# A change to a kernel

A Trainium2 kernel in Tile for eight cores. Each change is traced through the code before it is run; then its result is given, and at the end why.

## The inputs

From the reference program:

~~~python
D_MODEL = 2048
BATCH = 1
SEQ = 256
DEPTH = 1
ATTN_HEADS = 8
HEAD_DIM = 128
ATTN_WIDTH = ATTN_HEADS * HEAD_DIM
CONV_WIDTH = D_MODEL // 2
CONV_K = 3
MOBA_BLOCK = 256
MOBA_TOP_K = 3
QUERY_CHUNK = 64
D_FF = 4 * D_MODEL
PLE_DIM = 256
RMS_EPS = 1e-6
IN_SIZES = (ATTN_WIDTH, ATTN_WIDTH, ATTN_WIDTH, CONV_WIDTH, CONV_WIDTH, CONV_WIDTH, D_MODEL, D_MODEL)
IN_COLS = sum(IN_SIZES)
kernel_name = 'hybrid_moba_shortconv_block'
_drawn_inputs = setup_float32
def setup_float32(seed: int = 0) -> dict:
    key = jax.random.key(0)
    ks = jax.random.split(key, 16)
    f32 = jnp.float32
    def nrm(k, shape, scale):
        return jax.random.normal(k, shape, f32) * scale
    def gain(k, shape):
        return 1.0 + 0.05 * jax.random.normal(k, shape, f32)
    return {
        'x': nrm(ks[0], (BATCH, SEQ, D_MODEL), 1.0),
        'p': nrm(ks[1], (DEPTH, BATCH, SEQ, PLE_DIM), 1.0),
        'g_mix': gain(ks[2], (DEPTH, D_MODEL)),
        'w_in': nrm(ks[3], (DEPTH, D_MODEL, IN_COLS), D_MODEL ** -0.5),
        'g_q': gain(ks[4], (DEPTH, HEAD_DIM)),
        'g_k': gain(ks[5], (DEPTH, HEAD_DIM)),
        'w_conv': nrm(ks[6], (DEPTH, CONV_K, CONV_WIDTH), CONV_K ** -0.5),
        'w_attn_out': nrm(ks[7], (DEPTH, ATTN_WIDTH, D_MODEL), ATTN_WIDTH ** -0.5),
        'w_conv_out': nrm(ks[8], (DEPTH, CONV_WIDTH, D_MODEL), CONV_WIDTH ** -0.5),
        'w_o': nrm(ks[9], (DEPTH, D_MODEL, D_MODEL), D_MODEL ** -0.5),
        'g_mlp': gain(ks[10], (DEPTH, D_MODEL)),
        'w_up': nrm(ks[11], (DEPTH, D_MODEL, D_FF), D_MODEL ** -0.5),
        'w_down': nrm(ks[12], (DEPTH, D_FF, D_MODEL), D_FF ** -0.5),
        'g_ple': gain(ks[13], (DEPTH, D_MODEL)),
        'w_ple_gate': nrm(ks[14], (DEPTH, D_MODEL, D_MODEL), D_MODEL ** -0.5),
        'w_ple_proj': nrm(ks[15], (DEPTH, PLE_DIM, D_MODEL), PLE_DIM ** -0.5),
    }
def setup_float32(seed=0):
    import zlib
    import numpy as np
    out = dict(_drawn_inputs(seed))
    spreads = {}
    factors = {'g_q': 8.0, 'g_k': 8.0, 'g_ple': 23.076}
    for name, (base, spread) in spreads.items():
        noise = np.random.default_rng([zlib.crc32(name.encode()), seed]).standard_normal(out[name].shape)
        drawn = base * np.exp(spread * noise) if base else spread * noise
        out[name] = __import__('jax').numpy.asarray(drawn.astype(out[name].dtype))
    for name, factor in factors.items():
        out[name] = (out[name] * factor).astype(out[name].dtype)
    return out
def setup_inputs():
    return {k: jnp.asarray(v).astype(jnp.bfloat16) for k, v in setup_float32(0).items()}
~~~

## The kernel

This version passes the check below.

~~~python
import concourse.bass as bass
from concourse import mybir
BF = mybir.dt.bfloat16
F32 = mybir.dt.float32
ALU = mybir.AluOpType
ACTF = mybir.ActivationFunctionType
AX = mybir.AxisListType
G = [list(range(8))]
A8 = ("core_a", "core_b", "hbm")
EPS = 1e-6
NEG = -1e30
def input_shard_spec():
    return {
        "w_attn_out": (None, None, A8),
        "w_conv_out": (None, None, A8),
        "w_o": (None, None, A8),
        "w_up": (None, None, A8),
        "w_down": (None, A8, None),
        "w_ple_gate": (None, None, A8),
        "w_ple_proj": (None, None, A8),
        "w_conv": (None, None, A8),
        "g_mlp": (None, A8),
        "g_ple": (None, A8),
    }
def kernel(tc, ins, outs):
    nc = tc.nc
    out = outs[0]
    pid = nc.sync.partition_id()
    pid_a = nc.scalar.partition_id()
    V, S, P, T = nc.vector, nc.scalar, nc.gpsimd, nc.tensor
    SYNC = mybir.DependencyInfo(mybir.DependencyClass.Sync, mybir.DependencyReason.DATA)
    with tc.sbuf_pool(name="w", bufs=1) as wp, tc.sbuf_pool(name="ar", bufs=1) as ar, tc.sbuf_pool(name="sb", bufs=1) as sb, tc.psum_pool(name="ps", bufs=6) as ps, tc.psum_pool(name="pt", bufs=2) as pt:
        uid = [0]
        def tl(shape, dt=F32, pool=sb, tag=None):
            uid[0] += 1
            kw = {"tag": tag} if tag else {}
            return pool.tile(shape, dt, name=f"t{uid[0]}", **kw)
        def at_(off, shape, dt=F32):
            uid[0] += 1
            return ar.tile(shape, dt, name=f"a{uid[0]}", offset=off)
        def mmp(shape, dt=F32):
            uid[0] += 1
            return ps.tile(shape, dt, name=f"m{uid[0]}", tag="mm")
        def smp(shape, dt=F32):
            uid[0] += 1
            return pt.tile(shape, dt, name=f"s{uid[0]}", tag="sm")
        idf = tl([128, 128])
        P.memset(idf[:], 0.0)
        P.affine_select(out=idf[:], in_=idf[:], compare_op=ALU.not_equal, fill=1.0, base=0, pattern=[[-1, 128]], channel_multiplier=1)
        idb = tl([128, 128], BF)
        P.tensor_copy(out=idb[:], in_=idf[:])
        mask = tl([128, 384])
        P.memset(mask[:], 0.0)
        for o in (0, 256):
            P.affine_select(out=mask[:, o:o + 128], in_=mask[:, o:o + 128], compare_op=ALU.is_ge, fill=NEG, base=0, pattern=[[-1, 128]], channel_multiplier=1)
        inv128 = tl([128, 128], BF)
        P.memset(inv128[:], 1.0 / 128)
        epsc = tl([128, 1])
        P.memset(epsc[:], EPS)
        mhalf = tl([128, 2])
        P.memset(mhalf[:], -0.5)
        onec = tl([128, 2], BF)
        P.memset(onec[:], 1.0)
        loads = []
        def load(dst, src, gated=True, eng=None):
            d = (eng or nc.sync).dma_start(out=dst, in_=src)
            if gated:
                if len(loads) >= 2:
                    tc.add_manual_dep(d.ins, loads[-2].ins.name, SYNC, reason="pace")
                loads.append(d)
            return d
        xt = at_(40 * 1024, [128, 2, 2048], BF)
        xv = ins["x"][0].rearrange("(t p) c -> p t c", p=128)
        for q in range(4):
            load(xt[:, :, 512 * q:512 * q + 512], xv[:, :, 512 * q:512 * q + 512], gated=False)
        gr = tl([32, 128], BF)
        P.memset(gr[:], 0.0)
        load(gr[0:16, :], ins["g_mix"][0].rearrange("(k p) -> k p", p=128), False, S)
        load(gr[16:18, :], ins["g_mlp"][0].rearrange("(k p) -> k p", p=128), False, S)
        load(gr[18:20, :], ins["g_ple"][0].rearrange("(k p) -> k p", p=128), False, S)
        load(gr[20:21, :], ins["g_q"][:, :], False, S)
        load(gr[21:22, :], ins["g_k"][:, :], False, S)
        load(gr[22:25, :], ins["w_conv"][0], False, S)
        wz = {}
        def load_z(nm, base, off, w):
            wz[nm] = at_(off * 1024, [128, 16, w], BF)
            load(wz[nm][:], ins["w_in"][0, :, bass.ds(pid * w + base, w)].rearrange("(k p) c -> p k c", p=128))
        for i, nm in enumerate(("q", "k", "v")):
            load_z(nm, 1024 * i, 4 * i, 128)
        xo = tl([128, 2, 256], BF)
        load(xo[:], ins["x"][0, :, bass.ds(pid_a * 256, 256)].rearrange("(t p) c -> p t c", p=128), False, S)
        pn = tl([128, 2, 256], BF)
        load(pn[:], ins["p"][0, 0].rearrange("(t p) c -> p t c", p=128), False, S)
        wpp = tl([128, 2, 256], BF, wp)
        load(wpp[:], ins["w_ple_proj"][0].rearrange("(k p) c -> p k c", p=128), False, S)
        for nm, i in (("cc", 4), ("cx", 5), ("cb", 3)):
            load_z(nm, 1024 * i, 4 * i, 128)
        load_z("ga", 6144, 24, 256)
        load_z("gc", 8192, 32, 256)
        wao = tl([128, 8, 256], BF, wp)
        load(wao[:], ins["w_attn_out"][0].rearrange("(k p) c -> p k c", p=128))
        wco = tl([128, 8, 256], BF, wp)
        load(wco[:], ins["w_conv_out"][0].rearrange("(k p) c -> p k c", p=128))
        wo = tl([128, 16, 256], BF, wp)
        load(wo[:], ins["w_o"][0].rearrange("(k p) c -> p k c", p=128))
        wup = []
        for i in range(8):
            w = tl([128, 2, 1024], BF, wp)
            load(w[:], ins["w_up"][0, 256 * i:256 * i + 256, :].rearrange("(k p) c -> p k c", p=128))
            wup.append(w)
        wdn = []
        for i in range(8):
            w = tl([128, 2048], BF, wp) if i < 6 else at_((32 + 4 * (i - 6)) * 1024, [128, 2048], BF)
            load(w[:], ins["w_down"][0, 128 * i:128 * i + 128, :])
            wdn.append(w)
        wg = at_(24 * 1024, [128, 16, 256], BF)
        load(wg[:], ins["w_ple_gate"][0].rearrange("(k p) c -> p k c", p=128))
        gps = smp([128, 32], BF)
        T.transpose(gps[:], gr[:], idb[0:32, 0:32])
        gT = tl([128, 32])
        V.tensor_copy(out=gT[:], in_=gps[:])
        gqs = tl([128, 1])
        V.tensor_scalar(out=gqs[:], in0=gT[:, 20:21], scalar1=128.0 ** -0.5, scalar2=None, op0=ALU.mult)
        hT = at_(48 * 1024, [128, 16, 256], BF)
        ssx = tl([128, 2, 4])
        junk = tl([128, 512], BF)
        for q in range(4):
            tp = mmp([128, 4, 256], BF)
            for k in range(4):
                for t in range(2):
                    T.transpose(tp[:, k, 128 * t:128 * t + 128], xt[:, t, 512 * q + 128 * k:512 * q + 128 * k + 128], idb[:])
            V.tensor_tensor(out=hT[:, 4 * q:4 * q + 4, :], in0=tp[:], in1=gT[:, 4 * q:4 * q + 4].unsqueeze(2).to_broadcast([128, 4, 256]), op=ALU.mult)
            for t in range(2):
                S.activation(out=junk[:], in_=xt[:, t, 512 * q:512 * q + 512], func=ACTF.Square, accum_out=ssx[:, t, q:q + 1])
        ms = tl([128, 2])
        V.tensor_reduce(out=ms[:], in_=ssx[:], axis=AX.X, op=ALU.add)
        V.tensor_scalar(out=ms[:], in0=ms[:], scalar1=1.0 / 2048, scalar2=EPS, op0=ALU.mult, op1=ALU.add)
        rstd = tl([128, 2])
        P.tensor_tensor(out=rstd[:], in0=ms[:], in1=mhalf[:], op=ALU.pow)
        def bcast_rows(dst, col):
            rep = tl([128, 128], tag="rep")
            V.tensor_copy(out=rep[:], in_=col.to_broadcast([128, 128]))
            bp = smp([128, 128])
            T.matmul(bp[:], rep[:], idf[:], start=True, stop=True)
            V.tensor_copy(out=dst, in_=bp[:])
        rbc = tl([128, 256])
        for t in range(2):
            bcast_rows(rbc[:, 128 * t:128 * t + 128], rstd[:, t:t + 1])
        rbc2 = tl([128, 256])
        V.tensor_tensor(out=rbc2[:], in0=rbc[:], in1=rbc[:], op=ALU.mult)
        def zmm(nm, c0=0, t0=0, tn=256, dst=None):
            p_ = dst if dst is not None else mmp([128, tn])[:]
            for k in range(16):
                T.matmul(p_, wz[nm][:, k, c0:c0 + 128], hT[:, k, t0:t0 + tn], start=(k == 0), stop=(k == 15))
            return p_
        qk = at_(40 * 1024, [128, 2, 256])
        V.tensor_tensor(out=qk[:, 0, :], in0=zmm("q"), in1=rbc[:], op=ALU.mult)
        V.tensor_tensor(out=qk[:, 1, :], in0=zmm("k"), in1=rbc[:], op=ALU.mult)
        sqk = at_(42 * 1024, [128, 2, 256], BF)
        S.activation(out=sqk[:], in_=qk[:], func=ACTF.Square)
        vp = mmp([128, 2, 128])
        for t in range(2):
            for k in range(16):
                T.matmul(vp[:, t, :], hT[:, k, 128 * t:128 * t + 128], wz["v"][:, k, :], start=(k == 0), stop=(k == 15))
        vn = tl([128, 2, 128], BF)
        for t in range(2):
            S.activation(out=vn[:, t, :], in_=vp[:, t, :], func=ACTF.Copy, scale=rstd[:, t:t + 1])
        msp = mmp([128, 512])
        T.matmul(msp[:], inv128[:], sqk[:].rearrange("p a b -> p (a b)"), start=True, stop=True)
        rqk = at_(43 * 1024, [128, 2, 256])
        S.activation(out=rqk[:].rearrange("p a b -> p (a b)"), in_=msp[:], func=ACTF.Ln, bias=epsc[:])
        S.activation(out=rqk[:], in_=rqk[:], func=ACTF.Exp, scale=-0.5)
        qkn = at_(45 * 1024, [128, 2, 256])
        V.scalar_tensor_tensor(out=qkn[:, 0, :], in0=qk[:, 0, :], scalar=gqs[:], in1=rqk[:, 0, :], op0=ALU.mult, op1=ALU.mult)
        V.scalar_tensor_tensor(out=qkn[:, 1, :], in0=qk[:, 1, :], scalar=gT[:, 21:22], in1=rqk[:, 1, :], op0=ALU.mult, op1=ALU.mult)
        cc_p = zmm("cc")
        scp = mmp([128, 384])
        T.matmul(scp[:, 0:128], qkn[:, 0, 0:128], qkn[:, 1, 0:128], start=True, stop=True)
        T.matmul(scp[:, 128:384], qkn[:, 0, 128:256], qkn[:, 1, :], start=True, stop=True)
        sm = at_(0, [128, 384])
        V.tensor_tensor(out=sm[:], in0=scp[:], in1=mask[:], op=ALU.add)
        nm_ = tl([128, 2])
        V.tensor_reduce(out=nm_[:, 0:1], in_=sm[:, 0:128], axis=AX.X, op=ALU.max, negate=True)
        V.tensor_reduce(out=nm_[:, 1:2], in_=sm[:, 128:384], axis=AX.X, op=ALU.max, negate=True)
        pr = at_(1536, [128, 384])
        lsum = tl([128, 2])
        S.activation(out=pr[:, 0:128], in_=sm[:, 0:128], func=ACTF.Exp, bias=nm_[:, 0:1], accum_out=lsum[:, 0:1])
        S.activation(out=pr[:, 128:384], in_=sm[:, 128:384], func=ACTF.Exp, bias=nm_[:, 1:2], accum_out=lsum[:, 1:2])
        cx_p = zmm("cx")
        rl = tl([128, 2])
        V.reciprocal(out=rl[:], in_=lsum[:])
        pb = at_(3072, [128, 384], BF)
        V.tensor_scalar(out=pb[:, 0:128], in0=pr[:, 0:128], scalar1=rl[:, 0:1], scalar2=None, op0=ALU.mult)
        V.tensor_scalar(out=pb[:, 128:384], in0=pr[:, 128:384], scalar1=rl[:, 1:2], scalar2=None, op0=ALU.mult)
        ptp = mmp([128, 3, 128], BF)
        for i in range(3):
            T.transpose(ptp[:, i, :], pb[:, 128 * i:128 * i + 128], idb[:])
        pT = at_(3072 + 768, [128, 3, 128], BF)
        V.tensor_copy(out=pT[:], in_=ptp[:])
        ov = mmp([128, 256])
        T.matmul(ov[:, 0:128], vn[:, 0, :], pT[:, 0, :], start=True, stop=True)
        T.matmul(ov[:, 128:256], vn[:, 0, :], pT[:, 1, :], start=True, stop=False)
        T.matmul(ov[:, 128:256], vn[:, 1, :], pT[:, 2, :], start=False, stop=True)
        at = tl([128, 256], BF)
        S.activation(out=at[:], in_=ov[:], func=ACTF.Copy)
        r1a = tl([128, 8, 256], BF)
        r1c = tl([128, 8, 256], BF)
        r2 = [tl([128, 8, 256], BF) for _ in range(2)]
        r3 = [tl([128, 8, 256], BF) for _ in range(2)]
        r3s = [tl([128, 8, 1]) for _ in range(2)]
        r4 = [[tl([128, 8, 128], BF) for _ in range(2)] for _ in range(2)]
        r5 = [[tl([128, 8, 128], BF) for _ in range(2)] for _ in range(2)]
        r5s = [tl([128, 8, 1]) for _ in range(2)]
        r6 = [tl([128, 8, 256], BF) for _ in range(2)]
        shared = [r1a, r1c, *r2, *r3, *r3s, *r4[0], *r4[1], *r5[0], *r5[1], *r5s, *r6]
        with tc.collective(replica_groups=G, shared_outs=[b[:] for b in shared], sems=len(shared)) as cx:
            slot = {id(b): s for b, s in zip(shared, cx.sems)}
            def gather(dst, src):
                inc = cx.remote_dma_broadcast_einops(dst[:], src, remote_sem=slot[id(dst)], repeat="R p f -> S p R f")
                cx.wait_inc(slot[id(dst)], inc, acquire=[dst[:]])
            def a2a(dst, src):
                inc = cx.remote_dma_broadcast_einops(dst[:], src, remote_sem=slot[id(dst)], rearrange="R p S f -> S p R f")
                cx.wait_inc(slot[id(dst)], inc, acquire=[dst[:]])
            gather(r1a, at[:])
            cb_p = zmm("cb")
            ca = at_(5 * 1024, [128, 256])
            V.tensor_tensor(out=ca[:], in0=cc_p, in1=rbc2[:], op=ALU.mult)
            u = at_(6 * 1024, [128, 258])
            P.memset(u[:, 0:2], 0.0)
            V.tensor_tensor(out=u[:, 2:258], in0=cx_p, in1=ca[:], op=ALU.mult)
            cy = at_(8 * 1024, [128, 256])
            V.tensor_scalar(out=cy[:], in0=u[:, 0:256], scalar1=gT[:, 22:23], scalar2=None, op0=ALU.mult)
            V.scalar_tensor_tensor(out=cy[:], in0=u[:, 1:257], scalar=gT[:, 23:24], in1=cy[:], op0=ALU.mult, op1=ALU.add)
            V.scalar_tensor_tensor(out=cy[:], in0=u[:, 2:258], scalar=gT[:, 24:25], in1=cy[:], op0=ALU.mult, op1=ALU.add)
            cbs = at_(9 * 1024, [128, 256])
            V.tensor_tensor(out=cbs[:], in0=cb_p, in1=rbc[:], op=ALU.mult)
            cv = tl([128, 256], BF)
            V.tensor_tensor(out=cv[:], in0=cbs[:], in1=cy[:], op=ALU.mult)
            gather(r1c, cv[:])
            xop = smp([128, 2, 256], BF)
            for j in range(2):
                for t in range(2):
                    T.transpose(xop[:, j, 128 * t:128 * t + 128], xo[:, t, 128 * j:128 * j + 128], idb[:])
            xoT = tl([128, 2, 256])
            V.tensor_copy(out=xoT[:], in_=xop[:])
            pTp = smp([128, 2, 256], BF)
            for j in range(2):
                for t in range(2):
                    T.transpose(pTp[:, j, 128 * t:128 * t + 128], pn[:, t, 128 * j:128 * j + 128], idb[:])
            pTs = tl([128, 2, 256], BF)
            V.tensor_copy(out=pTs[:], in_=pTp[:])
            pph = tl([128, 2, 256])
            for t in range(2):
                pp = smp([128, 256])
                for k in range(2):
                    T.matmul(pp[:], pTs[:, k, 128 * t:128 * t + 128], wpp[:, k, :], start=(k == 0), stop=(k == 1))
                S.activation(out=pph[:, t, :], in_=pp[:], func=ACTF.Copy, scale=0.5)
            ta = at_(12 * 1024, [128, 2, 256])
            tg = {"ga": ta, "gc": at_(14 * 1024, [128, 2, 256])}
            def gates(h):
                hs = slice(128 * h, 128 * h + 128)
                for nm in ("ga", "gc"):
                    gp = mmp([128, 2, 128])
                    for j in range(2):
                        zmm(nm, 128 * j, 128 * h, 128, gp[:, j, :])
                    gz = tl([128, 2, 128], tag="gz")
                    V.tensor_tensor(out=gz[:], in0=gp[:], in1=rbc[:, hs].unsqueeze(1).to_broadcast([128, 2, 128]), op=ALU.mult)
                    S.activation(out=tg[nm][:, :, hs], in_=gz[:], func=ACTF.Tanh, scale=0.5)
            def outproj(h):
                hs = slice(128 * h, 128 * h + 128)
                parts = []
                for w, r, nm in ((wao, r1a, "ga"), (wco, r1c, "gc")):
                    yp = mmp([128, 2, 128])
                    for j in range(2):
                        for k in range(8):
                            T.matmul(yp[:, j, :], w[:, k, 128 * j:128 * j + 128], r[:, k, hs], start=(k == 0), stop=(k == 7))
                    m = tl([128, 2, 128], tag="m" + nm)
                    V.scalar_tensor_tensor(out=m[:], in0=tg[nm][:, :, hs], scalar=1.0, in1=yp[:], op0=ALU.add, op1=ALU.mult)
                    parts.append(m)
                mg = tl([128, 2, 128], BF)
                V.tensor_tensor(out=mg[:], in0=parts[0][:], in1=parts[1][:], op=ALU.add)
                gather(r2[h], mg[:].rearrange("p a b -> p (a b)"))
            r1T = at_(20 * 1024, [128, 2, 256])
            r1g = at_(22 * 1024, [128, 2, 256])
            def oproj(h):
                hs = slice(128 * h, 128 * h + 128)
                rp = mmp([128, 2, 128])
                for j in range(2):
                    for k in range(16):
                        T.matmul(rp[:, j, :], wo[:, k, 128 * j:128 * j + 128], r2[h][:, k // 2, 128 * (k % 2):128 * (k % 2) + 128], start=(k == 0), stop=(k == 15))
                V.scalar_tensor_tensor(out=r1T[:, :, hs], in0=rp[:], scalar=0.5, in1=xoT[:, :, hs], op0=ALU.mult, op1=ALU.add)
                h2 = tl([128, 2, 128], BF)
                V.tensor_tensor(out=h2[:], in0=r1T[:, :, hs], in1=gT[:, 16:18].unsqueeze(2).to_broadcast([128, 2, 128]), op=ALU.mult)
                gather(r3[h], h2[:].rearrange("p a b -> p (a b)"))
                V.tensor_tensor(out=r1g[:, :, hs], in0=r1T[:, :, hs], in1=gT[:, 18:20].unsqueeze(2).to_broadcast([128, 2, 128]), op=ALU.mult)
                sq = tl([128, 2, 128], BF, tag="sq")
                S.activation(out=sq[:], in_=r1T[:, :, hs], func=ACTF.Square)
                sp = smp([128, 1])
                for j in range(2):
                    T.matmul(sp[:], sq[:, j, :], onec[:, 0:1], start=(j == 0), stop=(j == 1))
                ss = tl([128, 1])
                V.tensor_copy(out=ss[:], in_=sp[:])
                gather(r3s[h], ss[:])
            uT = [at_((16 + 2 * i) * 1024, [128, 8, 128], BF) for i in range(2)]
            r1bc = [tl([128, 128]) for _ in range(2)]
            def rms1(h):
                s_ = tl([128, 1], tag="s1")
                V.tensor_reduce(out=s_[:], in_=r3s[h][:].rearrange("p a b -> p (a b)"), axis=AX.X, op=ALU.add)
                V.tensor_scalar(out=s_[:], in0=s_[:], scalar1=1.0 / 2048, scalar2=EPS, op0=ALU.mult, op1=ALU.add)
                i_ = tl([128, 1], tag="s2")
                V.reciprocal(out=i_[:], in_=s_[:])
                bcast_rows(r1bc[h][:], i_[:, 0:1])
            def up(h):
                for f in range(8):
                    p_ = mmp([128, 128])
                    for k in range(16):
                        T.matmul(p_[:], wup[k // 2][:, k % 2, 128 * f:128 * f + 128], r3[h][:, k // 2, 128 * (k % 2):128 * (k % 2) + 128], start=(k == 0), stop=(k == 15))
                    V.tensor_scalar(out=uT[h][:, f, :], in0=p_[:], scalar1=0.0, scalar2=None, op0=ALU.max)
                    V.tensor_tensor(out=uT[h][:, f, :], in0=uT[h][:, f, :], in1=uT[h][:, f, :], op=ALU.mult)
            def down(h):
                for j in range(2):
                    sd = at_((48 + 4 * h + 2 * j) * 1024, [128, 8, 128], BF)
                    for g in range(2):
                        p_ = mmp([128, 4, 128])
                        for i in range(4):
                            c = 2 * (4 * g + i) + j
                            for f in range(8):
                                T.matmul(p_[:, i, :], wdn[f][:, 128 * c:128 * c + 128], uT[h][:, f, :], start=(f == 0), stop=(f == 7))
                        V.tensor_tensor(out=sd[:, 4 * g:4 * g + 4, :], in0=p_[:], in1=r1bc[h][:].unsqueeze(1).to_broadcast([128, 4, 128]), op=ALU.mult)
                    a2a(r4[h][j], sd[:])
            q0 = [tl([128, 256]) for _ in range(2)]
            r2T = tl([128, 2, 256])
            def reduce2(h):
                hs = slice(128 * h, 128 * h + 128)
                sp = smp([128, 1])
                qp = mmp([128, 256])
                for j in range(2):
                    ap_ = mmp([128, 128])
                    for r in range(8):
                        T.matmul(ap_[:], idb[:], r4[h][j][:, r, :], start=(r == 0), stop=(r == 7))
                    h3 = tl([128, 128], BF)
                    V.scalar_tensor_tensor(out=h3[:], in0=ap_[:], scalar=gT[:, 18 + j:19 + j], in1=r1g[:, j, hs], op0=ALU.mult, op1=ALU.add)
                    gather(r5[h][j], h3[:])
                    V.tensor_tensor(out=r2T[:, j, hs], in0=ap_[:], in1=r1T[:, j, hs], op=ALU.add)
                    sq = tl([128, 128], BF, tag="sq2")
                    S.activation(out=sq[:], in_=r2T[:, j, hs], func=ACTF.Square)
                    T.matmul(sp[:], sq[:], onec[:, 0:1], start=(j == 0), stop=(j == 1))
                ss = tl([128, 1])
                V.tensor_copy(out=ss[:], in_=sp[:])
                gather(r5s[h], ss[:])
                for j in range(2):
                    T.transpose(qp[:, 128 * j:128 * j + 128], r2T[:, j, hs], idf[:])
                V.tensor_tensor(out=q0[h][:], in0=qp[:], in1=pph[:, h, :], op=ALU.add)
            def gate(h):
                gp = mmp([128, 256])
                for j in range(2):
                    for r in range(8):
                        T.matmul(gp[:], r5[h][j][:, r, :], wg[:, 2 * r + j, :], start=(j == 0 and r == 0), stop=(j == 1 and r == 7))
                s_ = tl([128, 1], tag="s1")
                V.tensor_reduce(out=s_[:], in_=r5s[h][:].rearrange("p a b -> p (a b)"), axis=AX.X, op=ALU.add)
                V.tensor_scalar(out=s_[:], in0=s_[:], scalar1=4.0 / 2048, scalar2=4 * EPS, op0=ALU.mult, op1=ALU.add)
                i_ = tl([128, 1], tag="s2")
                P.tensor_tensor(out=i_[:], in0=s_[:], in1=mhalf[:, 0:1], op=ALU.pow)
                t_ = tl([128, 256], tag="gt")
                S.activation(out=t_[:], in_=gp[:], func=ACTF.Tanh, scale=i_[:, 0:1])
                V.tensor_tensor(out=t_[:], in0=t_[:], in1=pph[:, h, :], op=ALU.mult)
                o_ = tl([128, 256], BF)
                V.tensor_tensor(out=o_[:], in0=t_[:], in1=q0[h][:], op=ALU.add)
                gather(r6[h], o_[:])
                nc.sync.dma_start(out=out[0, 128 * h:128 * h + 128, :], in_=r6[h][:].rearrange("p a b -> p (a b)"))
            gates(0)
            outproj(0)
            gates(1)
            oproj(0)
            outproj(1)
            rms1(0)
            up(0)
            oproj(1)
            rms1(1)
            down(0)
            up(1)
            reduce2(0)
            gate(0)
            down(1)
            reduce2(1)
            gate(1)
~~~

## The check

Each version is built for the chip and then run in the instruction-level simulator with its race detector on. The run must end, and the outputs must be finite and agree with the reference within bounds. A version can fail by a data race, a semaphore race, a deadlock, NaN or inf, wrong values, a read of memory that it has not written, or a refusal by the build. The simulator fills memory that was never written with NaN and refuses most reads of bytes that still belong to an earlier tile. Tile gives a tile its slot at its first write; tiles of one tag take their slots in the order in which the code first writes them, while other ready work may be reordered; a deadlock over slots is found when the kernel is built. The race detector takes semaphore waits and drains, with what follows from them, as order. Queue order serves between TensorE's matmuls and transposes, except in the row-tile case below; on another engine it does not order a compute instruction's write after an earlier compute instruction's read, whatever the distance. It also counts as data races, when nothing orders them, two engines on one PSUM bank and 32-partition quadrant, reads included; two matmuls from different row tiles of one tiling mode into one bank and quadrant; and two Pool instructions in which different Q7 cores both read or both write the same 16 partitions, the cores being counted from each operand's start partition. A wait on an engine's compute instruction covers its earlier compute instructions. Most reads of SBUF or PSUM bytes last written under another tensor's name are refused, padding included.

## Change 1, to the kernel above

~~~diff
--- before.py
+++ after.py
@@ -9,6 +9,7 @@
 A8 = ("core_a", "core_b", "hbm")
 EPS = 1e-6
 NEG = -1e30
+DEPTH = 3
 def input_shard_spec():
     return {
         "w_attn_out": (None, None, A8),
@@ -18,7 +19,6 @@
         "w_down": (None, A8, None),
         "w_ple_gate": (None, None, A8),
         "w_ple_proj": (None, None, A8),
-        "w_conv": (None, None, A8),
         "g_mlp": (None, A8),
         "g_ple": (None, A8),
     }
@@ -44,80 +44,71 @@
         def smp(shape, dt=F32):
             uid[0] += 1
             return pt.tile(shape, dt, name=f"s{uid[0]}", tag="sm")
+        half = (pid_a // 2) * 256
+        gr = tl([28, 128], BF)
+        S.dma_start(out=gr[0:16, :], in_=ins["g_mix"][0].rearrange("(k p) -> k p", p=128))
+        S.dma_start(out=gr[16:18, :], in_=ins["g_mlp"][0].rearrange("(k p) -> k p", p=128))
+        S.dma_start(out=gr[18:20, :], in_=ins["g_ple"][0].rearrange("(k p) -> k p", p=128))
+        S.dma_start(out=gr[20:21, :], in_=ins["g_q"][:, :])
+        S.dma_start(out=gr[21:22, :], in_=ins["g_k"][:, :])
+        for j in range(2):
+            S.dma_start(out=gr[22 + 3 * j:25 + 3 * j, :], in_=ins["w_conv"][0, :, bass.ds(half + 128 * j, 128)])
+        loads = []
+        def load(dst, src, eng=None):
+            d = nc.sync.dma_start(out=dst, in_=src)
+            if len(loads) >= DEPTH:
+                tc.add_manual_dep(d.ins, loads[-DEPTH].ins.name, SYNC, reason="pace")
+            loads.append(d)
+            return d
+        xt = at_(40 * 1024, [128, 2, 2048], BF)
+        xv = ins["x"][0].rearrange("(t p) c -> p t c", p=128)
+        for q in range(4):
+            nc.sync.dma_start(out=xt[:, :, 512 * q:512 * q + 512], in_=xv[:, :, 512 * q:512 * q + 512])
         idf = tl([128, 128])
         P.memset(idf[:], 0.0)
         P.affine_select(out=idf[:], in_=idf[:], compare_op=ALU.not_equal, fill=1.0, base=0, pattern=[[-1, 128]], channel_multiplier=1)
         idb = tl([128, 128], BF)
         P.tensor_copy(out=idb[:], in_=idf[:])
-        mask = tl([128, 384])
+        epsc = tl([128, 1])
+        P.memset(epsc[:], EPS)
+        mhalf = tl([128, 1])
+        P.memset(mhalf[:], -0.5)
+        mask = tl([128, 256])
         P.memset(mask[:], 0.0)
-        for o in (0, 256):
-            P.affine_select(out=mask[:, o:o + 128], in_=mask[:, o:o + 128], compare_op=ALU.is_ge, fill=NEG, base=0, pattern=[[-1, 128]], channel_multiplier=1)
+        P.affine_select(out=mask[:, 128:256], in_=mask[:, 128:256], compare_op=ALU.is_ge, fill=NEG, base=0, pattern=[[-1, 128]], channel_multiplier=1)
         inv128 = tl([128, 128], BF)
         P.memset(inv128[:], 1.0 / 128)
-        epsc = tl([128, 1])
-        P.memset(epsc[:], EPS)
-        mhalf = tl([128, 2])
-        P.memset(mhalf[:], -0.5)
         onec = tl([128, 2], BF)
         P.memset(onec[:], 1.0)
-        loads = []
-        def load(dst, src, gated=True, eng=None):
-            d = (eng or nc.sync).dma_start(out=dst, in_=src)
-            if gated:
-                if len(loads) >= 2:
-                    tc.add_manual_dep(d.ins, loads[-2].ins.name, SYNC, reason="pace")
-                loads.append(d)
-            return d
-        xt = at_(40 * 1024, [128, 2, 2048], BF)
-        xv = ins["x"][0].rearrange("(t p) c -> p t c", p=128)
-        for q in range(4):
-            load(xt[:, :, 512 * q:512 * q + 512], xv[:, :, 512 * q:512 * q + 512], gated=False)
-        gr = tl([32, 128], BF)
-        P.memset(gr[:], 0.0)
-        load(gr[0:16, :], ins["g_mix"][0].rearrange("(k p) -> k p", p=128), False, S)
-        load(gr[16:18, :], ins["g_mlp"][0].rearrange("(k p) -> k p", p=128), False, S)
-        load(gr[18:20, :], ins["g_ple"][0].rearrange("(k p) -> k p", p=128), False, S)
-        load(gr[20:21, :], ins["g_q"][:, :], False, S)
-        load(gr[21:22, :], ins["g_k"][:, :], False, S)
-        load(gr[22:25, :], ins["w_conv"][0], False, S)
         wz = {}
-        def load_z(nm, base, off, w):
-            wz[nm] = at_(off * 1024, [128, 16, w], BF)
-            load(wz[nm][:], ins["w_in"][0, :, bass.ds(pid * w + base, w)].rearrange("(k p) c -> p k c", p=128))
-        for i, nm in enumerate(("q", "k", "v")):
-            load_z(nm, 1024 * i, 4 * i, 128)
+        seg0 = (pid % 2) * 3072 + (pid // 2) * 256
+        def load_z(nm, base, off, n=2):
+            wz[nm] = at_(off * 1024, [128, 16, 256], BF)
+            sv = ins["w_in"][0, :, bass.ds(base, 256)].rearrange("(k p) c -> p k c", p=128)
+            m = 16 // n
+            for i in range(n):
+                load(wz[nm][:, m * i:m * i + m, :], sv[:, m * i:m * i + m, :])
+        load_z("s1", seg0 + 1024, 8, 4)
+        load_z("s0", seg0, 0)
+        load_z("s2", seg0 + 2048, 16)
+        load_z("ga", pid * 256 + 6144, 24)
+        load_z("gc", pid * 256 + 8192, 32)
         xo = tl([128, 2, 256], BF)
-        load(xo[:], ins["x"][0, :, bass.ds(pid_a * 256, 256)].rearrange("(t p) c -> p t c", p=128), False, S)
-        pn = tl([128, 2, 256], BF)
-        load(pn[:], ins["p"][0, 0].rearrange("(t p) c -> p t c", p=128), False, S)
-        wpp = tl([128, 2, 256], BF, wp)
-        load(wpp[:], ins["w_ple_proj"][0].rearrange("(k p) c -> p k c", p=128), False, S)
-        for nm, i in (("cc", 4), ("cx", 5), ("cb", 3)):
-            load_z(nm, 1024 * i, 4 * i, 128)
-        load_z("ga", 6144, 24, 256)
-        load_z("gc", 8192, 32, 256)
+        load(xo[:], ins["x"][0, :, bass.ds(pid * 256, 256)].rearrange("(t p) c -> p t c", p=128))
         wao = tl([128, 8, 256], BF, wp)
         load(wao[:], ins["w_attn_out"][0].rearrange("(k p) c -> p k c", p=128))
         wco = tl([128, 8, 256], BF, wp)
         load(wco[:], ins["w_conv_out"][0].rearrange("(k p) c -> p k c", p=128))
         wo = tl([128, 16, 256], BF, wp)
-        load(wo[:], ins["w_o"][0].rearrange("(k p) c -> p k c", p=128))
-        wup = []
-        for i in range(8):
-            w = tl([128, 2, 1024], BF, wp)
-            load(w[:], ins["w_up"][0, 256 * i:256 * i + 256, :].rearrange("(k p) c -> p k c", p=128))
-            wup.append(w)
-        wdn = []
-        for i in range(8):
-            w = tl([128, 2048], BF, wp) if i < 6 else at_((32 + 4 * (i - 6)) * 1024, [128, 2048], BF)
-            load(w[:], ins["w_down"][0, 128 * i:128 * i + 128, :])
-            wdn.append(w)
-        wg = at_(24 * 1024, [128, 16, 256], BF)
-        load(wg[:], ins["w_ple_gate"][0].rearrange("(k p) c -> p k c", p=128))
-        gps = smp([128, 32], BF)
-        T.transpose(gps[:], gr[:], idb[0:32, 0:32])
-        gT = tl([128, 32])
+        for i in range(2):
+            load(wo[:, 8 * i:8 * i + 8, :], ins["w_o"][0, 1024 * i:1024 * i + 1024, :].rearrange("(k p) c -> p k c", p=128))
+        pn = tl([128, 2, 256], BF)
+        load(pn[:], ins["p"][0, 0].rearrange("(t p) c -> p t c", p=128))
+        wpp = tl([128, 2, 256], BF, wp)
+        load(wpp[:], ins["w_ple_proj"][0].rearrange("(k p) c -> p k c", p=128))
+        gps = smp([128, 28], BF)
+        T.transpose(gps[:], gr[:], idb[0:28, 0:28])
+        gT = tl([128, 28])
         V.tensor_copy(out=gT[:], in_=gps[:])
         gqs = tl([128, 1])
         V.tensor_scalar(out=gqs[:], in0=gT[:, 20:21], scalar1=128.0 ** -0.5, scalar2=None, op0=ALU.mult)
@@ -134,77 +125,53 @@
                 S.activation(out=junk[:], in_=xt[:, t, 512 * q:512 * q + 512], func=ACTF.Square, accum_out=ssx[:, t, q:q + 1])
         ms = tl([128, 2])
         V.tensor_reduce(out=ms[:], in_=ssx[:], axis=AX.X, op=ALU.add)
-        V.tensor_scalar(out=ms[:], in0=ms[:], scalar1=1.0 / 2048, scalar2=EPS, op0=ALU.mult, op1=ALU.add)
         rstd = tl([128, 2])
-        P.tensor_tensor(out=rstd[:], in0=ms[:], in1=mhalf[:], op=ALU.pow)
+        S.activation(out=rstd[:], in_=ms[:], func=ACTF.Ln, scale=1.0 / 2048, bias=epsc[:])
+        S.activation(out=rstd[:], in_=rstd[:], func=ACTF.Exp, scale=-0.5)
         def bcast_rows(dst, col):
             rep = tl([128, 128], tag="rep")
             V.tensor_copy(out=rep[:], in_=col.to_broadcast([128, 128]))
             bp = smp([128, 128])
             T.matmul(bp[:], rep[:], idf[:], start=True, stop=True)
             V.tensor_copy(out=dst, in_=bp[:])
+        def zseg(nm, n=2):
+            p_ = mmp([128, 2, 256])
+            m = 16 // n
+            for q in range(n):
+                for j in range(2):
+                    for k in range(m * q, m * q + m):
+                        T.matmul(p_[:, j, :], wz[nm][:, k, 128 * j:128 * j + 128], hT[:, k, :], start=(k == 0 and j == 0), stop=(k == 15 and j == 1))
+            return p_
+        z1 = zseg("s1", 4)
         rbc = tl([128, 256])
         for t in range(2):
             bcast_rows(rbc[:, 128 * t:128 * t + 128], rstd[:, t:t + 1])
-        rbc2 = tl([128, 256])
-        V.tensor_tensor(out=rbc2[:], in0=rbc[:], in1=rbc[:], op=ALU.mult)
-        def zmm(nm, c0=0, t0=0, tn=256, dst=None):
-            p_ = dst if dst is not None else mmp([128, tn])[:]
-            for k in range(16):
-                T.matmul(p_, wz[nm][:, k, c0:c0 + 128], hT[:, k, t0:t0 + tn], start=(k == 0), stop=(k == 15))
-            return p_
-        qk = at_(40 * 1024, [128, 2, 256])
-        V.tensor_tensor(out=qk[:, 0, :], in0=zmm("q"), in1=rbc[:], op=ALU.mult)
-        V.tensor_tensor(out=qk[:, 1, :], in0=zmm("k"), in1=rbc[:], op=ALU.mult)
-        sqk = at_(42 * 1024, [128, 2, 256], BF)
-        S.activation(out=sqk[:], in_=qk[:], func=ACTF.Square)
-        vp = mmp([128, 2, 128])
+        rbb = rbc[:].unsqueeze(1).to_broadcast([128, 2, 256])
+        def norm(zp, gain, off):
+            raw = at_(off, [128, 2, 256])
+            V.tensor_tensor(out=raw[:], in0=zp[:], in1=rbb, op=ALU.mult)
+            sq = at_(off + 2048, [128, 2, 256], BF)
+            S.activation(out=sq[:], in_=raw[:], func=ACTF.Square)
+            mp = mmp([128, 512])
+            T.matmul(mp[:], inv128[:], sq[:].rearrange("p a b -> p (a b)"), start=True, stop=True)
+            rn = at_(off + 3072, [128, 2, 256])
+            rnf = rn[:].rearrange("p a b -> p (a b)")
+            S.activation(out=rnf, in_=mp[:], func=ACTF.Ln, bias=epsc[:])
+            S.activation(out=rnf, in_=rnf, func=ACTF.Exp, scale=-0.5)
+            nn = at_(off + 5120, [128, 2, 256])
+            V.scalar_tensor_tensor(out=nn[:], in0=raw[:], scalar=gain, in1=rn[:], op0=ALU.mult, op1=ALU.mult)
+            return raw, nn
+        z0 = zseg("s0")
+        ccs, kn = norm(z1, gT[:, 21:22], 56 * 1024)
+        vp = mmp([128, 2, 256])
         for t in range(2):
             for k in range(16):
-                T.matmul(vp[:, t, :], hT[:, k, 128 * t:128 * t + 128], wz["v"][:, k, :], start=(k == 0), stop=(k == 15))
-        vn = tl([128, 2, 128], BF)
+                T.matmul(vp[:, t, :], hT[:, k, 128 * t:128 * t + 128], wz["s2"][:, k, :], start=(k == 0), stop=(k == 15))
+        cbs, qn = norm(z0, gqs[:], 64 * 1024)
+        vn = tl([128, 2, 256], BF)
         for t in range(2):
             S.activation(out=vn[:, t, :], in_=vp[:, t, :], func=ACTF.Copy, scale=rstd[:, t:t + 1])
-        msp = mmp([128, 512])
-        T.matmul(msp[:], inv128[:], sqk[:].rearrange("p a b -> p (a b)"), start=True, stop=True)
-        rqk = at_(43 * 1024, [128, 2, 256])
-        S.activation(out=rqk[:].rearrange("p a b -> p (a b)"), in_=msp[:], func=ACTF.Ln, bias=epsc[:])
-        S.activation(out=rqk[:], in_=rqk[:], func=ACTF.Exp, scale=-0.5)
-        qkn = at_(45 * 1024, [128, 2, 256])
-        V.scalar_tensor_tensor(out=qkn[:, 0, :], in0=qk[:, 0, :], scalar=gqs[:], in1=rqk[:, 0, :], op0=ALU.mult, op1=ALU.mult)
-        V.scalar_tensor_tensor(out=qkn[:, 1, :], in0=qk[:, 1, :], scalar=gT[:, 21:22], in1=rqk[:, 1, :], op0=ALU.mult, op1=ALU.mult)
-        cc_p = zmm("cc")
-        scp = mmp([128, 384])
-        T.matmul(scp[:, 0:128], qkn[:, 0, 0:128], qkn[:, 1, 0:128], start=True, stop=True)
-        T.matmul(scp[:, 128:384], qkn[:, 0, 128:256], qkn[:, 1, :], start=True, stop=True)
-        sm = at_(0, [128, 384])
-        V.tensor_tensor(out=sm[:], in0=scp[:], in1=mask[:], op=ALU.add)
-        nm_ = tl([128, 2])
-        V.tensor_reduce(out=nm_[:, 0:1], in_=sm[:, 0:128], axis=AX.X, op=ALU.max, negate=True)
-        V.tensor_reduce(out=nm_[:, 1:2], in_=sm[:, 128:384], axis=AX.X, op=ALU.max, negate=True)
-        pr = at_(1536, [128, 384])
-        lsum = tl([128, 2])
-        S.activation(out=pr[:, 0:128], in_=sm[:, 0:128], func=ACTF.Exp, bias=nm_[:, 0:1], accum_out=lsum[:, 0:1])
-        S.activation(out=pr[:, 128:384], in_=sm[:, 128:384], func=ACTF.Exp, bias=nm_[:, 1:2], accum_out=lsum[:, 1:2])
-        cx_p = zmm("cx")
-        rl = tl([128, 2])
-        V.reciprocal(out=rl[:], in_=lsum[:])
-        pb = at_(3072, [128, 384], BF)
-        V.tensor_scalar(out=pb[:, 0:128], in0=pr[:, 0:128], scalar1=rl[:, 0:1], scalar2=None, op0=ALU.mult)
-        V.tensor_scalar(out=pb[:, 128:384], in0=pr[:, 128:384], scalar1=rl[:, 1:2], scalar2=None, op0=ALU.mult)
-        ptp = mmp([128, 3, 128], BF)
-        for i in range(3):
-            T.transpose(ptp[:, i, :], pb[:, 128 * i:128 * i + 128], idb[:])
-        pT = at_(3072 + 768, [128, 3, 128], BF)
-        V.tensor_copy(out=pT[:], in_=ptp[:])
-        ov = mmp([128, 256])
-        T.matmul(ov[:, 0:128], vn[:, 0, :], pT[:, 0, :], start=True, stop=True)
-        T.matmul(ov[:, 128:256], vn[:, 0, :], pT[:, 1, :], start=True, stop=False)
-        T.matmul(ov[:, 128:256], vn[:, 1, :], pT[:, 2, :], start=False, stop=True)
-        at = tl([128, 256], BF)
-        S.activation(out=at[:], in_=ov[:], func=ACTF.Copy)
-        r1a = tl([128, 8, 256], BF)
-        r1c = tl([128, 8, 256], BF)
+        r1 = [tl([128, 8, 256], BF) for _ in range(2)]
         r2 = [tl([128, 8, 256], BF) for _ in range(2)]
         r3 = [tl([128, 8, 256], BF) for _ in range(2)]
         r3s = [tl([128, 8, 1]) for _ in range(2)]
@@ -212,7 +179,7 @@
         r5 = [[tl([128, 8, 128], BF) for _ in range(2)] for _ in range(2)]
         r5s = [tl([128, 8, 1]) for _ in range(2)]
         r6 = [tl([128, 8, 256], BF) for _ in range(2)]
-        shared = [r1a, r1c, *r2, *r3, *r3s, *r4[0], *r4[1], *r5[0], *r5[1], *r5s, *r6]
+        shared = [*r1, *r2, *r3, *r3s, *r4[0], *r4[1], *r5[0], *r5[1], *r5s, *r6]
         with tc.collective(replica_groups=G, shared_outs=[b[:] for b in shared], sems=len(shared)) as cx:
             slot = {id(b): s for b, s in zip(shared, cx.sems)}
             def gather(dst, src):
@@ -221,22 +188,72 @@
             def a2a(dst, src):
                 inc = cx.remote_dma_broadcast_einops(dst[:], src, remote_sem=slot[id(dst)], rearrange="R p S f -> S p R f")
                 cx.wait_inc(slot[id(dst)], inc, acquire=[dst[:]])
-            gather(r1a, at[:])
-            cb_p = zmm("cb")
-            ca = at_(5 * 1024, [128, 256])
-            V.tensor_tensor(out=ca[:], in0=cc_p, in1=rbc2[:], op=ALU.mult)
-            u = at_(6 * 1024, [128, 258])
-            P.memset(u[:, 0:2], 0.0)
-            V.tensor_tensor(out=u[:, 2:258], in0=cx_p, in1=ca[:], op=ALU.mult)
-            cy = at_(8 * 1024, [128, 256])
-            V.tensor_scalar(out=cy[:], in0=u[:, 0:256], scalar1=gT[:, 22:23], scalar2=None, op0=ALU.mult)
-            V.scalar_tensor_tensor(out=cy[:], in0=u[:, 1:257], scalar=gT[:, 23:24], in1=cy[:], op0=ALU.mult, op1=ALU.add)
-            V.scalar_tensor_tensor(out=cy[:], in0=u[:, 2:258], scalar=gT[:, 24:25], in1=cy[:], op0=ALU.mult, op1=ALU.add)
-            cbs = at_(9 * 1024, [128, 256])
-            V.tensor_tensor(out=cbs[:], in0=cb_p, in1=rbc[:], op=ALU.mult)
-            cv = tl([128, 256], BF)
-            V.tensor_tensor(out=cv[:], in0=cbs[:], in1=cy[:], op=ALU.mult)
-            gather(r1c, cv[:])
+            cand = [tl([128, 2, 256], BF) for _ in range(2)]
+            xTp = smp([128, 2, 256], BF)
+            for j in range(2):
+                for t in range(2):
+                    T.transpose(xTp[:, j, 128 * t:128 * t + 128], vn[:, t, 128 * j:128 * j + 128], idb[:])
+            u = at_(0, [128, 2, 258])
+            P.memset(u[:, :, 0:2], 0.0)
+            cy = at_(2560, [128, 2, 256])
+            def conv():
+                V.tensor_tensor(out=u[:, :, 2:258], in0=xTp[:], in1=ccs[:], op=ALU.mult)
+                for j in range(2):
+                    V.tensor_scalar(out=cy[:, j], in0=u[:, j, 0:256], scalar1=gT[:, 22 + 3 * j:23 + 3 * j], scalar2=None, op0=ALU.mult)
+                    for i in (1, 2):
+                        V.scalar_tensor_tensor(out=cy[:, j], in0=u[:, j, i:i + 256], scalar=gT[:, 22 + 3 * j + i:23 + 3 * j + i], in1=cy[:, j], op0=ALU.mult, op1=ALU.add)
+                for h in range(2):
+                    hs = slice(128 * h, 128 * h + 128)
+                    V.tensor_tensor(out=cand[h][:, 1].rearrange("p (a b) -> p a b", a=2), in0=cbs[:, :, hs], in1=cy[:, :, hs], op=ALU.mult)
+            par = nc.vector.partition_id() % 2
+            def attend(h):
+                nk = 128 * (h + 1)
+                sp = mmp([128, 2, nk])
+                for j in range(2):
+                    T.matmul(sp[:, j, :], qn[:, j, 128 * h:128 * h + 128], kn[:, j, 0:nk], start=True, stop=True)
+                sm = at_(8192 + 1024 * h, [128, 2, nk])
+                V.tensor_tensor(out=sm[:], in0=sp[:], in1=mask[:, 256 - nk:256].unsqueeze(1).to_broadcast([128, 2, nk]), op=ALU.add)
+                nm_ = tl([128, 2])
+                V.tensor_reduce(out=nm_[:], in_=sm[:], axis=AX.X, op=ALU.max, negate=True)
+                ls = tl([128, 2])
+                for j in range(2):
+                    S.activation(out=sm[:, j, :], in_=sm[:, j, :], func=ACTF.Exp, bias=nm_[:, j:j + 1], accum_out=ls[:, j:j + 1])
+                rl = tl([128, 2])
+                V.reciprocal(out=rl[:], in_=ls[:])
+                pb = at_(6144 + 512 * h, [128, 2, nk], BF)
+                for j in range(2):
+                    V.tensor_scalar(out=pb[:, j, :], in0=sm[:, j, :], scalar1=rl[:, j:j + 1], scalar2=None, op0=ALU.mult)
+                tp = mmp([128, 2, nk], BF)
+                for j in range(2):
+                    for i in range(h + 1):
+                        T.transpose(tp[:, j, 128 * i:128 * i + 128], pb[:, j, 128 * i:128 * i + 128], idb[:])
+                pT = at_(4608 + 512 * h, [128, 2, nk], BF)
+                V.tensor_copy(out=pT[:], in_=tp[:])
+                ov = mmp([128, 256])
+                for j in range(2):
+                    for i in range(h + 1):
+                        T.matmul(ov[:, 128 * j:128 * j + 128], vn[:, i, 128 * j:128 * j + 128], pT[:, j, 128 * i:128 * i + 128], start=(i == 0), stop=(i == h))
+                S.activation(out=cand[h][:, 0], in_=ov[:], func=ACTF.Copy)
+                pay = tl([128, 256], BF)
+                V.tensor_copy(out=pay[:], in_=cand[h][:, bass.ds(par, 1)].rearrange("p a b -> p (a b)"))
+                gather(r1[h], pay[:])
+            attend(0)
+            conv()
+            attend(1)
+            wup = []
+            for i in range(4):
+                w = tl([128, 16, 256], BF, wp) if i < 3 else at_(56 * 1024, [128, 16, 256], BF)
+                for q in range(2):
+                    load(w[:, 8 * q:8 * q + 8, :], ins["w_up"][0, 1024 * q:1024 * q + 1024, 256 * i:256 * i + 256].rearrange("(k p) c -> p k c", p=128))
+                wup.append(w)
+            wdn = []
+            for i in range(8):
+                w = tl([128, 2048], BF, wp) if i < 3 else at_((0, 4, 32, 36, 64)[i - 3] * 1024, [128, 2048], BF)
+                load(w[:], ins["w_down"][0, 128 * i:128 * i + 128, :])
+                wdn.append(w)
+            wg = at_(24 * 1024, [128, 16, 256], BF)
+            for i in range(2):
+                load(wg[:, 8 * i:8 * i + 8, :], ins["w_ple_gate"][0, 1024 * i:1024 * i + 1024, :].rearrange("(k p) c -> p k c", p=128))
             xop = smp([128, 2, 256], BF)
             for j in range(2):
                 for t in range(2):
@@ -262,18 +279,19 @@
                 for nm in ("ga", "gc"):
                     gp = mmp([128, 2, 128])
                     for j in range(2):
-                        zmm(nm, 128 * j, 128 * h, 128, gp[:, j, :])
+                        for k in range(16):
+                            T.matmul(gp[:, j, :], wz[nm][:, k, 128 * j:128 * j + 128], hT[:, k, hs], start=(k == 0), stop=(k == 15))
                     gz = tl([128, 2, 128], tag="gz")
                     V.tensor_tensor(out=gz[:], in0=gp[:], in1=rbc[:, hs].unsqueeze(1).to_broadcast([128, 2, 128]), op=ALU.mult)
                     S.activation(out=tg[nm][:, :, hs], in_=gz[:], func=ACTF.Tanh, scale=0.5)
             def outproj(h):
                 hs = slice(128 * h, 128 * h + 128)
                 parts = []
-                for w, r, nm in ((wao, r1a, "ga"), (wco, r1c, "gc")):
+                for i, (w, nm) in enumerate(((wao, "ga"), (wco, "gc"))):
                     yp = mmp([128, 2, 128])
                     for j in range(2):
                         for k in range(8):
-                            T.matmul(yp[:, j, :], w[:, k, 128 * j:128 * j + 128], r[:, k, hs], start=(k == 0), stop=(k == 7))
+                            T.matmul(yp[:, j, :], w[:, k, 128 * j:128 * j + 128], r1[h][:, 2 * (k // 2) + i, 128 * (k % 2):128 * (k % 2) + 128], start=(k == 0), stop=(k == 7))
                     m = tl([128, 2, 128], tag="m" + nm)
                     V.scalar_tensor_tensor(out=m[:], in0=tg[nm][:, :, hs], scalar=1.0, in1=yp[:], op0=ALU.add, op1=ALU.mult)
                     parts.append(m)
@@ -310,26 +328,39 @@
                 i_ = tl([128, 1], tag="s2")
                 V.reciprocal(out=i_[:], in_=s_[:])
                 bcast_rows(r1bc[h][:], i_[:, 0:1])
-            def up(h):
+            def up(h, f):
+                p_ = mmp([128, 128])
+                for k in range(16):
+                    T.matmul(p_[:], wup[f // 2][:, k, 128 * (f % 2):128 * (f % 2) + 128], r3[h][:, k // 2, 128 * (k % 2):128 * (k % 2) + 128], start=(k == 0), stop=(k == 15))
+                rl = tl([128, 128], tag="relu%d" % (f % 2))
+                S.activation(out=rl[:], in_=p_[:], func=ACTF.Relu)
+                V.tensor_tensor(out=uT[h][:, f, :], in0=rl[:], in1=rl[:], op=ALU.mult)
+            def scale_a2a(h, j, tiles):
+                sd = at_((48 + 4 * h + 2 * j) * 1024, [128, 8, 128], BF)
+                for g in range(2):
+                    V.tensor_tensor(out=sd[:, 4 * g:4 * g + 4, :], in0=tiles[g][:], in1=r1bc[h][:].unsqueeze(1).to_broadcast([128, 4, 128]), op=ALU.mult)
+                a2a(r4[h][j], sd[:])
+            def down0():
+                ts = [[mmp([128, 4, 128]) for _ in range(2)] for _ in range(2)]
                 for f in range(8):
-                    p_ = mmp([128, 128])
-                    for k in range(16):
-                        T.matmul(p_[:], wup[k // 2][:, k % 2, 128 * f:128 * f + 128], r3[h][:, k // 2, 128 * (k % 2):128 * (k % 2) + 128], start=(k == 0), stop=(k == 15))
-                    V.tensor_scalar(out=uT[h][:, f, :], in0=p_[:], scalar1=0.0, scalar2=None, op0=ALU.max)
-                    V.tensor_tensor(out=uT[h][:, f, :], in0=uT[h][:, f, :], in1=uT[h][:, f, :], op=ALU.mult)
-            def down(h):
-                for j in range(2):
-                    sd = at_((48 + 4 * h + 2 * j) * 1024, [128, 8, 128], BF)
+                    for j in range(2):
+                        for g in range(2):
+                            for i in range(4):
+                                c = 2 * (4 * g + i) + j
+                                T.matmul(ts[j][g][:, i, :], wdn[f][:, 128 * c:128 * c + 128], uT[0][:, f, :], start=(f == 0 and i == 0), stop=(f == 7 and i == 3))
+                for j in range(2):
+                    scale_a2a(0, j, ts[j])
+            def down1():
+                for j in range(2):
+                    ts = [mmp([128, 4, 128]) for _ in range(2)]
                     for g in range(2):
-                        p_ = mmp([128, 4, 128])
                         for i in range(4):
                             c = 2 * (4 * g + i) + j
                             for f in range(8):
-                                T.matmul(p_[:, i, :], wdn[f][:, 128 * c:128 * c + 128], uT[h][:, f, :], start=(f == 0), stop=(f == 7))
-                        V.tensor_tensor(out=sd[:, 4 * g:4 * g + 4, :], in0=p_[:], in1=r1bc[h][:].unsqueeze(1).to_broadcast([128, 4, 128]), op=ALU.mult)
-                    a2a(r4[h][j], sd[:])
-            q0 = [tl([128, 256]) for _ in range(2)]
-            r2T = tl([128, 2, 256])
+                                T.matmul(ts[g][:, i, :], wdn[f][:, 128 * c:128 * c + 128], uT[1][:, f, :], start=(f == 0), stop=(f == 7))
+                    scale_a2a(1, j, ts)
+            q0 = [at_((10 + i) * 1024, [128, 256]) for i in range(2)]
+            r2T = at_(8 * 1024, [128, 2, 256])
             def reduce2(h):
                 hs = slice(128 * h, 128 * h + 128)
                 sp = smp([128, 1])
@@ -370,17 +401,19 @@
                 nc.sync.dma_start(out=out[0, 128 * h:128 * h + 128, :], in_=r6[h][:].rearrange("p a b -> p (a b)"))
             gates(0)
             outproj(0)
+            oproj(0)
             gates(1)
-            oproj(0)
             outproj(1)
+            oproj(1)
             rms1(0)
-            up(0)
-            oproj(1)
             rms1(1)
-            down(0)
-            up(1)
+            for c in range(4):
+                for h in range(2):
+                    for f in (2 * c, 2 * c + 1):
+                        up(h, f)
+            down0()
             reduce2(0)
             gate(0)
-            down(1)
+            down1()
             reduce2(1)
             gate(1)
~~~

### Trace

1. The hunks, in order.
- `DEPTH = 3`; `w_conv` leaves the shard spec and so arrives whole.
- The prologue is reordered: `gr` becomes [28,128], with two `w_conv` slices at partitions 22 and 25; pacing reaches three loads back; `mask` becomes [128,256].
- `load_z` brings three 256-column segments `s0`, `s1`, `s2` (arena 0, 8, 16 KiB), chosen by core parity, plus `ga` and `gc`.
- `rstd` comes from Ln and Exp on ScalarE; `zseg` packs two groups into one bank; `norm` uses arena 56 to 63 and 64 to 71 KiB.
- `r1a`/`r1c` become `r1[0]`/`r1[1]`. `cand`, `conv`, `attend` and `pay` are new, called as `attend(0)`, `conv()`, `attend(1)`.
- `wup`, `wdn` and `wg` loads move down and are laid out anew.
- `outproj` indexes `r1[h]` by slot parity. `up` is split per f and uses Relu; `down` splits into `down0` and `down1`; `q0` and `r2T` move to the arena; the calls are reordered.

2. Does `gr` have unwritten rows without its memset? Rows 0-15, 16-17, 18-19, 20, 21, 22-24 and 25-27 are all loaded, 28 in total. The largest `w_conv` column is 768 + 128 + 128 = 1024, the width of the tensor. The transpose uses `idb[0:28, 0:28]`, which matches. Closed.

3. Do the segments hold the right columns? Core 0: `seg0` = 0, so 0, 1024, 2048 are q, k, v. Core 1: 3072, so 3072, 4096, 5120 are the conv b, c and x parts. Core 7: 3072 + 768 = 3840, and its `s2` ends at 3840 + 2048 + 256 = 6144, which is where the conv columns end. `u` is `xTp` (x times rstd) times `ccs` (c times rbc), the old product. Closed.

4. Is one start per bank enough in `zseg`? [128,2,256] F32 is 2048 bytes, one bank. The first matmul, q=0, j=0, k=0, has start. The first for j=1 has none; its columns' bits were cleared and nothing has written them since, so it overwrites, and k=1 adds. The last, j=1, k=15, stops. The Trainium skill's PSUM page gives exactly this idiom (`first_mm` only on the first matmul in the bank, disjoint columns). `down0` does likewise: f=0, i=0 starts, i=1..3 overwrite at f=0, and f=1..7 add. Four such tiles are open at once, within six slots. Closed.

5. Arena bytes. `s0` at 0-8192 is followed by `u` (2064 bytes), `cy` 2560-4608, `pT` 4608-5120 and 5120-6144, and `pb` 6144-6656 and 6656-7680. `sm` is 8192-9216 and 9216-11264, in `s1`'s bytes. No two of these overlap while both are in use. `wup[3]` takes 56-64 KiB after `ccs` and `kn`; `wdn[3]`, `wdn[4]` and `wdn[7]` take 0, 4 and 64 KiB after the attention buffers. `wdn[5]` and `wdn[6]` at 32 and 36 KiB wait for `gc`, whose last reader is `gates(1)`.

6. Does that wait close a cycle? `gates(1)` now follows `oproj(0)` in the mm tag. `oproj(0)` needs `wo`, `xoT` and `r2[0]`, hence `wao`, `wco` and `r1[0]`; all of their loads precede `wdn[5]` in the pacing chain. No loader waits on itself. Space: the arena gains 15 KiB, `wp` loses 8 KiB of `wup` and 12 KiB of `wdn`, and `sb` loses `q0` and `r2T`, so the total shrinks. Closed.

7. Who writes `cand` before it is read? Its writers are `S.activation(out=cand[h][:, 0], in_=ov[:], func=ACTF.Copy)` in `attend`, and in `conv`, for h = 0 and 1, `V.tensor_tensor(out=cand[h][:, 1]...`. The reader is in `attend`: `V.tensor_copy(out=pay[:], in_=cand[h][:, bass.ds(par, 1)]...`, with `par = nc.vector.partition_id() % 2`.

8. By hand, core 0 in `attend(0)`: par = 0, so `cand[0][:, 0]` is read, which the ScalarE copy has just written. Good. Core 1 in `attend(0)`: par = 1, so `cand[0][:, 1]`, the second 512 bytes of each partition, is read. Its only writer is in `conv()`, called after `attend(0)` returns.

9. Could the scheduler move `conv`'s write ahead of the read? Dependencies follow the traced order. The read is traced first and its dynamic slice may touch either half, so `conv`'s write of `cand[0][:, 1]` is a write after that read and is held behind it. Reordering cannot supply the value. `cand[0]` is a fresh tile in `sb` with its own name, and nothing clears it. The later trip is sound: in `attend(1)`, `cand[1][:, 1]` was written by `conv()`.

10. Consequence on cores 1, 3, 5 and 7: the first `pay` copy reads 512 bytes per partition that nothing has written, filled with NaN. `gather(r1[0], pay[:])` would carry them to every core's `r1[0]` slots 1, 3, 5, 7, and `outproj(0)` reads these with `wco` through `r1[h][:, 2 * (k // 2) + i, ...]` at i=1. So NaN in an output would follow if the read itself were let through.

11. The remaining places. In `attend`, each j group of `ov` finishes before the next starts, so the bank clear costs nothing. `mask[:, 256 - nk:256]` is the triangular half for h=0 and zeros plus the triangle for h=1, as wanted. `xTp` is one of two `sm` slots, and `conv` frees it before `xop` and `pTp` need both. `up` takes f in order, with `wup[f // 2]` holding 256 columns. `q0` and `r2T` at 8-12 KiB come after `sm`. Relu reads PSUM on ScalarE, which is legal.

12. Forecast. One fault, certain on every schedule: the first `attend` reads the conv half of `cand[0]` before `conv` has written it, on the odd cores. It comes before any output, and no race or deadlock precedes it. The kind is a read of never-written memory; NaN on the way is the same fault seen later.

Verdict before the run: it reads memory that it has not written, or goes out of bounds (chance of passing: 3 in 100).

### Result

The version read memory that it had not written, or went out of bounds.

~~~text
concourse.bass_interp.WorkerFailure: Worker process crashed during simulation: 2 (exit code 1), 4 (exit code 1), 6 (exit code 1), 8 (exit code 1)
Worker 2 raised RuntimeError: Attempt to read data for sbuf tensor t72_396 (id: 65) accessed memory that's uninitialized
(The other workers' errors are in this exception's `raised`, and on stderr.)
~~~

## Trying a fix

Steps 8 to 10 found this fault. Counting names from `gr` = `t1`, `t72` is `cand[0]`. Workers 2, 4, 6 and 8, numbered from 1, are the odd cores, where `par` is 1. The repair must put the writes of `conv` before the first `pay` copy; `cand[1]` already has that order.

~~~diff
--- before.py
+++ after.py
@@ -238,6 +238,6 @@
                 V.tensor_copy(out=pay[:], in_=cand[h][:, bass.ds(par, 1)].rearrange("p a b -> p (a b)"))
                 gather(r1[h], pay[:])
+            conv()
             attend(0)
-            conv()
             attend(1)
             wup = []
~~~

Both halves of both `cand` tiles then have a traced writer before the dynamic read. `conv` needs only `xTp`, `ccs`, `cbs`, `gT` and `u`, none made by `attend`; `u` and `cy` end at byte 4608, where `pT` begins, so no tile or byte is added. It takes no mm slot. The risk left is everything after the crash, unseen so far: the four open banks of `down0`, and the arena reuse. Recounted, these hold. Chance of passing: 88 in 100.

The patched version passed the check.

The run confirms that writing both halves of `cand[0]` before the first `pay` copy removes the failure, and that the rest of the change passes once reached; the patched version was not run on a chip. It cures the fault. It gives up the place of `conv` between the two `attend` calls: on cores with `par` 0 too, the first gather now follows `conv`. No other printed place needs the same mend.

## Why change 1 failed

The rule comes from the code and the message: a read traced ahead of its only writer gets bytes that nobody has written under that tile's name, and the dependency tracking then holds the writer behind the read.

Before the change these lines were protected by having two gathers: `gather(r1a, at[:])` and `gather(r1c, cv[:])` each followed the one write of its own source, on every core.

A chip would be harmed too (not run): odd cores would gather whatever SBUF held in place of the first-half conv result, and `outproj(0)` would use it.

The trace in hindsight. Steps 7 to 9 decided it, and they hold: the writers of `cand[0]`, the trip with `par` = 1, and the point that reordering cannot lift `conv`'s write above a read traced earlier. Recounted, the second half is 256 bf16 values, 512 bytes per partition, as step 8 says; the arena growth of 15 KiB and core 7's end column 6144 also stand. That the patched version passes with the rest of the change unaltered settles the doubts closed in steps 2 to 6 and 11 as far as this check goes.

To carry over. When a change picks between two producers' buffers with a core-dependent index, trace the read once for each index value and check that every producer it can select is written earlier in program order.
